# A change to a kernel

A Trainium2 kernel in raw Bass. Each change is traced through the code before it is run; then its result is given, and at the end why.

## The inputs

From the reference program:

~~~python
D_MODEL = 2048
BATCH = 1
SEQ = 256
DEPTH = 2
N_EVEN = (DEPTH + 1) // 2
N_ODD = DEPTH // 2
EPS = 1e-6
DA_WIDTH = D_MODEL // 2
DA_HEADS = 8
DA_HEAD_DIM = DA_WIDTH // DA_HEADS // 2
DA_V_DIM = 2 * DA_HEAD_DIM
ROPE_DIM = DA_HEAD_DIM // 4
ROPE_THETA = 500000.0
Q_BLOCK = 128
RW_WIDTH = D_MODEL // 2
RW_HEAD = 64
RW_HEADS = RW_WIDTH // RW_HEAD
DECAY_LORA = 64
AAA_LORA = 64
GATE_LORA = 32
RW_IN = 3 * RW_WIDTH + DECAY_LORA + AAA_LORA + GATE_LORA
RW_GN_EPS = 64e-5
EVEN_IN = 3 * DA_WIDTH + RW_IN
EVEN_OUT = DA_WIDTH + RW_WIDTH
HG_EXPAND = 128
HG_HEADS = D_MODEL // HG_EXPAND
HG_HEAD_DIM = D_MODEL // HG_HEADS
HG_CHUNK = 64
ODD_IN = 4 * D_MODEL
FFN_HIDDEN = -(-8 * D_MODEL // (3 * 256)) * 256
kernel_name = "hybrid_diffattn_rwkv7_hgrn2_swiglu"
_drawn_inputs = setup_inputs
def setup_inputs(seed: int = 0) -> dict:
    key = jax.random.key(seed)
    ks = iter(list(jax.random.split(key, 32)))
    nrm = lambda shape, scale: jax.random.normal(next(ks), shape, jnp.float32) * scale
    gain = lambda shape: 1.0 + nrm(shape, 0.02)
    D = D_MODEL
    return {
        "x": nrm((BATCH, SEQ, D), 1.0),
        "attn_norm_g": gain((DEPTH, D)),
        "ffn_norm_g": gain((DEPTH, D)),
        "final_norm_g": gain((D,)),
        "even_w_in": nrm((N_EVEN, D, EVEN_IN), D ** -0.5),
        "even_w_out": nrm((N_EVEN, EVEN_OUT, D), EVEN_OUT ** -0.5),
        "da_lambda": nrm((N_EVEN, 4, DA_HEAD_DIM), 0.1),
        "da_subln_g": gain((N_EVEN, DA_V_DIM)),
        "rw_mu": jax.random.uniform(next(ks), (N_EVEN, RW_IN), jnp.float32),
        "rw_w0": jax.random.uniform(next(ks), (N_EVEN, RW_WIDTH), jnp.float32, minval=-6.5, maxval=-1.5),
        "rw_w_up": nrm((N_EVEN, DECAY_LORA, RW_WIDTH), 0.1 * DECAY_LORA ** -0.5),
        "rw_a0": nrm((N_EVEN, RW_WIDTH), 0.1),
        "rw_a_up": nrm((N_EVEN, AAA_LORA, RW_WIDTH), 0.5 * AAA_LORA ** -0.5),
        "rw_g_up": nrm((N_EVEN, GATE_LORA, RW_WIDTH), GATE_LORA ** -0.5),
        "rw_k_k": 0.85 + nrm((N_EVEN, RW_WIDTH), 0.02),
        "rw_k_a": gain((N_EVEN, RW_WIDTH)),
        "rw_r_k": nrm((N_EVEN, RW_HEADS, RW_HEAD), 0.1),
        "rw_ln_w": gain((N_EVEN, RW_WIDTH)),
        "rw_ln_b": nrm((N_EVEN, RW_WIDTH), 0.01),
        "odd_w_in": nrm((N_ODD, D, ODD_IN), D ** -0.5),
        "odd_w_out": nrm((N_ODD, D, D), D ** -0.5),
        "hg_lower_bound": nrm((DEPTH, D), 1.0),
        "hg_norm_g": gain((N_ODD, HG_HEAD_DIM)),
        "ffn_w_gate": nrm((DEPTH, D, FFN_HIDDEN), D ** -0.5),
        "ffn_w_up": nrm((DEPTH, D, FFN_HIDDEN), D ** -0.5),
        "ffn_w_down": nrm((DEPTH, FFN_HIDDEN, D), FFN_HIDDEN ** -0.5),
    }
def setup_inputs(seed=0):
    import zlib
    import numpy as np
    out = dict(_drawn_inputs(seed))
    spreads = {}
    factors = {'ffn_norm_g': 2.744,
     'final_norm_g': 2.94,
     'da_subln_g': 3.776,
     'rw_w_up': 8.0,
     'rw_a0': 2.874,
     'rw_k_k': 7.378,
     'rw_k_a': 5.749,
     'rw_ln_w': 6.233,
     'rw_ln_b': 8.0,
     'hg_norm_g': 7.559}
    for name, (base, spread) in spreads.items():
        noise = np.random.default_rng([zlib.crc32(name.encode()), seed]).standard_normal(out[name].shape)
        drawn = base * np.exp(spread * noise) if base else spread * noise
        out[name] = __import__('jax').numpy.asarray(drawn.astype(out[name].dtype))
    for name, factor in factors.items():
        out[name] = (out[name] * factor).astype(out[name].dtype)
    return out
~~~

## The kernel

This version passes the check below. Parts that the changes do not touch are left out, as marked.

~~~python
from contextlib import ExitStack
import math
import numpy as np
import concourse.bass as bass
from concourse import mybir
F32 = mybir.dt.float32
F32R = mybir.dt.float32r
ACT = mybir.ActivationFunctionType
ALU = mybir.AluOpType
AX = mybir.AxisListType
P = 128
D = 2048
T = 256
KT = D // P
NRW = 8
NHG = 16
# ... lines 17 to 21 left out
HALF = KT // 2
LEVELS = 7
# ... lines 24 to 31 stand in the diff
C_CAUSAL = C_SIN + T
C_HALF = C_CAUSAL + 3 * P
# ... lines 34 to 36 left out
C_END = C_QUART + P
P_MU, P_W0, P_A0, P_KK, P_KA, P_RK = 0, 3, 4, 5, 6, 7
NPAR = 8
# ... lines 40 to 44 left out
def shape_constants():
    c = np.zeros((P, C_END), np.float32)
    i = np.arange(P)
# ... lines 48 to 57 stand in the diff
        m = (s // (2 * b) == t // (2 * b)) & ((s // b) % 2 == 0) & ((t // b) % 2 == 1)
        quarters = lambda a: np.concatenate([a[q:q + 32, q:q + 32] for q in range(0, P, 32)])
# ... lines 60 to 62 left out
        if l == 0:
            c[:, C_LOW0:C_LOW0 + 32] = quarters(m.T)
            c[:, C_IDQ:C_IDQ + 32] = quarters(np.eye(P))
# ... lines 66 to 69 left out
    inv = (1.0 / (np.float32(500000.0) ** (np.arange(0, 16, 2, dtype=np.float32) / np.float32(16)))).astype(np.float32)
    ang = (np.arange(T, dtype=np.float32)[None, :] * inv[:, None]).astype(np.float32)
    c[:, C_COS:C_COS + T] = 1.0
    for comp in range(2):
# ... lines 74 to 80 stand in the diff
    return c
def build(nc, xT, w_even, w_even_out, w_odd, w_odd_out, w_gu, w_down, consts, gains, par, par_ln, wa_up, g_up, out):
    with ExitStack() as ctx:
# ... lines 84 to 94 left out
        cst = sb("constants_sb", [P, C_END])
# ... lines 96 to 100 left out
        arena = sb("arena", [P, ARENA])
# ... lines 102 to 112 left out
        def flat(ap):
            return ap.rearrange("p a b -> p (a b)")
        def bc(ap, n):
            return ap.unsqueeze(1).broadcast_to([P, n, ap.shape[1]])
        r3 = take(3, T + 1)
        d3 = take(3, T)
        xm = take(3, T)
# ... lines 120 to 124 left out
        e2 = take(2, P)
        AR = take(2, 2, P)
        bk = take(2, T)
# ... lines 128 to 144 left out
        rn = take(T)
# ... lines 146 to 148 left out
        sgl = take(T)
        wa = take(P)
        gu = take(P)
        pj = take(NPAR)
        pln = take(2)
        aqk = take(2, T)
        av = take(T)
        aro = take(2, T)
        qk = take(2, T)
# ... lines 158 to 190 left out
        nsq = take(4, T)
        nss = take(T)
# ... lines 193 to 202 stand in the diff
        nlam = small[:, 7:8]
        lamt = small[:, 8:12]
        omka = small[:, 12:13]
# ... lines 206 to 222 left out
        def bank(b, n=1):
            return pm[:, b * 512:(b + n) * 512]
# ... lines 225 to 228 left out
        evac_done = sem("product_evacuated")
        half_added = sem("main_part_added")
        S = {}
# ... lines 232 to 248 left out
        def waits(eng, count, *names):
            for name in names:
                eng.wait_ge(S[name], count)
# ... lines 252 to 260 left out
            def high(self, act, half):
                ks = slice(half * HALF, half * HALF + HALF)
                act.wait_ge(landed[self.raw], self.loads * 16)
                act.wait_ge(half_done, 2 * self.n + half + 1)
                act.activation(wh[:, self.res, ks], raw[:, self.raw, ks], ACT.Copy).then_inc(high_done, 1)
            def low(self, dve, half):
                ks = slice(half * HALF, half * HALF + HALF)
                dve.wait_ge(high_done, 2 * self.n + half + 1)
                dve.tensor_tensor(wl[:, self.res, ks], raw[:, self.raw, ks],
                                  wh[:, self.res, ks].bitcast(F32), ALU.subtract).then_inc(low_done, 1)
# ... lines 271 to 337 left out
        ODD_EARLY = 4
        ODD_FIRST = ODD_EARLY + 1
# ... lines 340 to 345 left out
        for layer in range(2):
# ... lines 347 to 351 left out
            if layer == 0:
                ODD = n
                ODD_OUT = ODD + 4 * NHG
                n = ODD_OUT + KT + 1
        TOTAL = n
# ... lines 357 to 412 left out
        even_dst = [r3[:, 0, 1:], r3[:, 1, 1:], r3[:, 2, 1:], aqk[:, 0], aqk[:, 1], av]
        @block.gpsimd
        def _(pool):
            def scale(n, dst, done):
                evacuated(pool, n)
                pool.tensor_tensor(dst, dst, nrs, ALU.mult).then_inc(S[done], 1)
            def add_squares(m, rounds):
                pool.memset(nss, 0.0).then_inc(S["sq_sum"], 1)
                with pool.Fori(0, rounds) as i:
                    for u in range(4):
                        pool.wait_ge(S["sq"], m * KT + 4 * i + u + 1)
# ... lines 424 to 433 stand in the diff
                    pool.tensor_tensor(Xb[:, l % 2], Ld, bc(half_mask(l), 4), ALU.mult).then_inc(S["rw_X"], 1)
                pool.wait_ge(S["rw_TT"], 9 * j + 5)
                pool.wait_ge(S["rw_TQ"], 5 * j + 5)
                for out, rows, which, parts in ((T11, HALVES[0], 0, 2), (Tf, slice(0, P), 1, 4)):
                    pool.tensor_tensor(out[rows].rearrange("p n (a b) -> p n a b", a=parts),
                                       TT[rows, :, which].unsqueeze(2).broadcast_to([rows.stop, 4, parts, 32]),
                                       cst[rows, C_QUART:C_QUART + 32 * parts].rearrange("p (a b) -> p a b", a=parts).unsqueeze(1).broadcast_to([rows.stop, 4, parts, 32]),
                                       ALU.mult).then_inc(S["rw_Tf"], 1)
            def ffn(layer):
                pool.wait_ge(S["norm_rstd"], 2 + 2 * layer)
                first = FB * layer
                for m, (gate_up, down) in zip(PASSES, FFN[layer]):
                    with pool.Fori(0, m // 2) as i:
                        for b in range(2):
                            scale(Block(gate_up + 2 * b, i, 4).n, gate32[:, b], "gate_scaled")
# ... lines 449 to 459 left out
            waits(pool, NRW + 1, "rw_end", "at_end")
# ... lines 461 to 473 left out
        def _(act):
            def norm(m):
                act.wait_ge(S["sq_total"], m + 1)
                act.activation(nrs, bank(0)[:, 0:T], ACT.Ln, bias=c_eps, scale=1.0 / D).then_inc(S["norm_ln"], 1)
                act.wait_ge(S["norm_ln"], m + 1)
                act.activation(nrs, nrs, ACT.Exp, scale=-0.5).then_inc(S["norm_rstd"], 1)
            def high_part(k, gain):
                act.activation(hh[:, k], x[:, k], ACT.Copy, scale=gain).then_inc(S["h_high"], 1)
            waits(act, 1, "credits")
            act.preload_act_table_set("natural_log_exp_and_others")
            act.dma_start(wa, wa_up[0]).then_inc(S["rw_par"], 16)
            act.dma_start(pj, par[0]).then_inc(S["rw_par"], 16)
            act.dma_start(gu[0:32], g_up[0]).then_inc(S["rw_late"], 16)
            act.dma_start(pln, par_ln[0]).then_inc(S["rw_late"], 16)
# ... lines 488 to 497 left out
            def squares(qs):
                for q in qs:
                    act.activation(sq_all[:, 4 * q:4 * q + 4], x[:, 4 * q:4 * q + 4], ACT.Square).then_inc(S["sq"], 4)
# ... lines 501 to 515 left out
            act.activation(thw[0:64], xm[0:64, 0], ACT.Tanh).then_inc(S["low_acts"], 1)
            act.activation(thw[64:128], xm[64:128, 0], ACT.Copy).then_inc(S["low_acts"], 1)
            act.activation(sgl[0:32], xm[0:32, 1], ACT.Sigmoid).then_inc(S["low_acts"], 1)
# ... lines 519 to 546 stand in the diff
                if more:
                    waits(act, j + 1, "rw_rk", "rw_t1", "rw_kk", "rw_sq", "rw_a")
                    act.dma_start(wa, wa_up[j + 1]).then_inc(S["rw_par"], 16)
                    act.dma_start(pj, par[j + 1]).then_inc(S["rw_par"], 16)
# ... lines 551 to 554 left out
                def z_copy(l):
                    act.wait_ge(S["rw_Z"], 6 * j + l)
                    if l < LEVELS - 1:
                        act.activation(flat(Zs), bank(1)[:, 0:P], ACT.Copy).then_inc(S["rw_Zs"], 1)
                    else:
                        act.activation(flat(Zh)[HALVES[1]], bank(1)[HALVES[1], 0:256], ACT.Copy).then_inc(S["rw_Zs"], 1)
# ... lines 561 to 571 left out
                act.activation(flat(avn), bank(4)[:, 0:256], ACT.Copy).then_inc(S["at_vn"], 1)
# ... lines 573 to 579 left out
                for q in range(2):
                    act.activation(on[:, q], bank(5)[:, q * P:(q + 1) * P], ACT.Square, accum_out=ass[:, q:q + 1]).then_inc(S["at_ss"], 1)
                act.wait_ge(S["at_ss"], 2 * j + 2)
                act.activation(aln, ass, ACT.Ln, scale=1.0 / P, bias=c_eps).then_inc(S["at_ln"], 1)
                act.wait_ge(S["at_ln"], j + 1)
                act.activation(ars, aln, ACT.Exp, scale=-0.5, bias=c_ln08).then_inc(S["at_rs"], 1)
# ... lines 586 to 588 left out
                act.activation(flat(kbn), bank(5)[:, 0:256], ACT.Copy).then_inc(S["rw_kbn"], 1)
# ... lines 590 to 592 left out
                act.activation(nR[:, 0], bank(5)[:, 256:384], ACT.Copy, scale=-1.0).then_inc(S["rw_nR0"], 1)
                act.wait_ge(S["rw_U0"], j + 1)
                act.activation(Us[:, 0], bank(5)[:, 384:512], ACT.Copy).then_inc(S["rw_Us0"], 1)
                act.wait_ge(S["rw_R1"], j + 1)
                act.activation(nR[:, 1], bank(1)[:, 0:P], ACT.Copy, scale=-1.0).then_inc(S["rw_nR1"], 1)
# ... lines 598 to 603 stand in the diff
                act.activation(yrs, yvar, ACT.Ln, scale=1.0 / 64, bias=c_gn).then_inc(S["rw_yln"], 1)
                act.wait_ge(S["rw_yln"], j + 1)
                act.activation(yrs, yrs, ACT.Exp, scale=-0.5).then_inc(S["rw_yrs"], 1)
                act.preload_act_table_set("sigmoid_and_others")
# ... lines 608 to 621 stand in the diff
                at_end = base + KT == TOTAL
                if norm is None:
# ... lines 624 to 629 left out
                for k in range(KT):
# ... lines 631 to 636 left out
                    act.activation(nsq[:, k % 4], x[:, k], ACT.Square).then_inc(S["sq"], 1)
                    if at_end:
                        act.activation(x_gain[:, k], x[:, k], ACT.Copy, scale=gn[:, G_FIN + k:G_FIN + k + 1]).then_inc(S["x_gained"], 1)
# ... lines 640 to 680 left out
            def odd_step(h, last=False):
# ... lines 682 to 708 left out
                act.activation(ars, aln, ACT.Exp, scale=-0.5).then_inc(S["hg_rs"], 1)
# ... lines 710 to 729 left out
            for f in range(KT):
# ... lines 731 to 741 left out
                act.activation(nsq[:, f % 4], x[:, f], ACT.Square).then_inc(S["sq"], 1)
# ... lines 743 to 745 left out
        def _(dve):
            def low_part(k, gain):
                dve.scalar_tensor_tensor(hl[:, k], x[:, k], gain, hh[:, k].bitcast(F32), ALU.mult, ALU.subtract).then_inc(S["h_low"], 1)
            dve.sem_inc(low_done, 2 * RAW)
            for name in ("rw_end", "at_end", "hg_end"):
                dve.sem_inc(S[name], 1)
            dve.memset(c_eps, EPS)
# ... lines 753 to 758 stand in the diff
                Block(LOWRANK + n, narrow=True).result(dve)
                dve.tensor_scalar(dst, acc[n][:, 0:T], 1.0, None, ALU.mult).then_inc(evac_done, 1)
# ... lines 761 to 769 left out
            raw_sum(0, r3[:, low_home[0], 1:])
# ... lines 771 to 774 left out
            dve.tensor_tensor(sq_all[:, 0:8], sq_all[:, 0:8], sq_all[:, 8:16], ALU.add).then_inc(S["sq_sum"], 8)
            Block(LOWRANK + 3).low(dve, 0)
            dve.wait_ge(S["sq_sum"], 8)
            dve.tensor_tensor(sq_all[:, 0:4], sq_all[:, 0:4], sq_all[:, 4:8], ALU.add).then_inc(S["sq_sum"], 4)
            dve.wait_ge(S["sq_sum"], 12)
            dve.tensor_tensor(sq_all[:, 0:2], sq_all[:, 0:2], sq_all[:, 2:4], ALU.add).then_inc(S["sq_sum"], 2)
            dve.wait_ge(S["sq_sum"], 14)
            dve.tensor_tensor(nss, sq_all[:, 0], sq_all[:, 1], ALU.add).then_inc(S["sq_sum"], 3)
# ... lines 783 to 785 left out
            dve.memset(r3[:, :, 0:1], 0.0).then_inc(S["dve_once"], 1)
# ... lines 787 to 789 left out
            dve.wait_ge(evac_done, 5)
            dve.wait_ge(S["dve_once"], 2)
            for n in range(2):
# ... lines 793 to 795 left out
                dve.tensor_tensor(d3[:, n], home[:, 0:T], home[:, 1:], ALU.subtract).then_inc(S["dve_once"], 1)
                dve.wait_ge(S["dve_once"], 2 * n + 4)
                dve.scalar_tensor_tensor(xm[:, n], d3[:, n], gn[:, G_MUW + n:G_MUW + n + 1], home[:, 1:],
                                         ALU.mult, ALU.add).then_inc(S["low_mixed"], 1)
# ... lines 800 to 803 left out
            dve.tensor_tensor(homl, gn[:, G_LB1:G_LB1 + 16], gn[:, G_LB0:G_LB0 + 16], ALU.subtract).then_inc(S["lam_dve"], 1)
# ... lines 805 to 809 left out
            dve.tensor_tensor(lamt[:, 0:1], lamt[:, 3:4], lamt[:, 2:3], ALU.subtract).then_inc(S["lam_dve"], 1)
            dve.wait_ge(S["lam_dve"], 4)
            dve.tensor_scalar(nlam, lamt[:, 0:1], -LAM_INIT, None, ALU.add).then_inc(S["lam_dve"], 1)
            dve.wait_ge(S["lam_dve"], 5)
            def residual(this, k, count):
                a, b = this.result(dve)
# ... lines 816 to 821 stand in the diff
                def evacuate(u):
                    if not more and u >= 0:
                        residual(Block(EVEN_OUT + u, kt=KT - 2), u, u + 1)
                        return
# ... lines 826 to 847 stand in the diff
                dve.wait_ge(S["rw_b"], 2 * j + 2)
# ... lines 849 to 867 stand in the diff
                dve.tensor_tensor(otmp, rn, rn, ALU.mult).then_inc(S["rw_prep"], 1)
                dve.wait_ge(S["rw_prep"], 9 * j + 5)
                dve.scalar_tensor_tensor(otmp, otmp, -0.5, d3[:, 2], ALU.mult, ALU.mult).then_inc(S["rw_prep"], 1)
                dve.wait_ge(S["rw_prep"], 9 * j + 6)
                dve.scalar_tensor_tensor(otmp, otmp, 1.5, rn, ALU.add, ALU.mult).then_inc(S["rw_prep"], 1)
                dve.wait_ge(S["rw_prep"], 9 * j + 7)
                dve.tensor_tensor(d3[:, 1], d3[:, 1], otmp, ALU.mult).then_inc(S["rw_prep"], 1)
                dve.wait_ge(S["rw_prep"], 9 * j + 8)
# ... lines 876 to 882 stand in the diff
                dve.wait_ge(S["rw_ebm"], j + 1)
                dve.tensor_tensor(scl, ebm, e1[:, 0, P:P + 1], ALU.mult).then_inc(S["rw_scl"], 1)
                tri = bc(cst[:, C_TRI:C_TRI + 2 * P], 2)
# ... lines 886 to 896 stand in the diff
                dve.tensor_tensor(TT[:, :, 1], bc(cst[:, C_IDQ:C_IDQ + 32], 4), TT[:, :, 1], ALU.subtract).then_inc(S["rw_TQ"], 1)
                dve.wait_ge(S["rw_TQ"], 5 * j + 1)
                dve.transpose(TT[:, :, 0], TT[:, :, 1]).then_inc(S["rw_TT"], 1)
                def level(l):
                    dve.wait_ge(S["rw_TXT"], 6 * j + l)
                    if l < LEVELS - 2:
                        dve.tensor_tensor(TT[:, :, 0], TT[:, :, 0], bank(0)[:, 0:P].rearrange("p (n c) -> p n c", n=4), ALU.subtract).then_inc(S["rw_TT"], 1)
# ... lines 904 to 915 left out
                for c in range(2):
                    dve.tensor_tensor(prob[:, c], bank(4 + c)[:, 0:384], cst[:, C_CAUSAL:C_HALF], ALU.add).then_inc(S["at_sm"], 1)
# ... lines 918 to 934 left out
                for q, cols in ((0, slice(0, P)), (1, slice(P, 3 * P))):
                    dve.scalar_tensor_tensor(wq[:, cols], prob[:, 0, cols], asum[:, 2 * q:2 * q + 1], wq[:, cols], ALU.mult, ALU.add).then_inc(S["at_w"], 1)
# ... lines 937 to 958 left out
                dve.tensor_tensor(ml[:, j], atmp, mh[:, j].bitcast(F32), ALU.subtract).then_inc(S["at_end"], 1)
                low(12)
# ... lines 961 to 966 stand in the diff
                dve.wait_ge(S["rw_ymean"], 2 * j + 1)
                dve.tensor_scalar(ymean, ymean, 1.0 / 64, None, ALU.mult).then_inc(S["rw_ymean"], 1)
                dve.wait_ge(S["rw_ymean"], 2 * j + 2)
                dve.tensor_tensor(yc, y4, ymean.unsqueeze(2).broadcast_to([P, 4, 64]), ALU.subtract).then_inc(S["rw_yc"], 1)
                dve.wait_ge(S["rw_bonus"], j + 1)
# ... lines 972 to 981 stand in the diff
                dve.tensor_tensor(otmp, yT, bank(1)[:, 0:T], ALU.mult).then_inc(S["rw_out"], 1)
# ... lines 983 to 985 left out
                dve.tensor_tensor(ml[:, NRW + j], otmp, mh[:, NRW + j].bitcast(F32), ALU.subtract).then_inc(S["rw_end"], 1)
            dve.wait_ge(S["lam_act"], 2)
            dve.tensor_scalar(homl, hlb, -1.0, 1.0, ALU.mult, ALU.add)
            dve.wait_ge(S["consts_in"], 16)
            for u in range(2, 5):
# ... lines 991 to 996 stand in the diff
            def square(base, kt=KT, norm=None, gain=None):
                def one(k, u, this, ahead):
                    residual(this, k, k + 1 + first)
# ... lines 1000 to 1004 left out
                first = added[0]
                added[0] += KT
                at_end = base + KT == TOTAL
                with dve.Fori(0, KT // 4 - at_end) as i:
# ... lines 1009 to 1012 left out
            def ffn(layer, gain):
                first = FB * layer
                for m, (gate_up, down) in zip(PASSES, FFN[layer]):
                    with dve.Fori(0, m // 2) as i:
                        for b in range(2):
# ... lines 1018 to 1029 left out
                            dve.tensor_tensor(ml[:, 2 * i + b], hid32[:, b], mh[:, 2 * i + b].bitcast(F32), ALU.subtract).then_inc(S["hid_done"], 1)
# ... lines 1031 to 1037 left out
            dve.sem_inc(evac_done, 1)
# ... lines 1039 to 1054 left out
            def odd_step(h, last=False):
                def low(half):
                    Block(ODD + 4 + half // 2, h, 4).low(dve, half % 2)
# ... lines 1058 to 1136 left out
                dve.tensor_tensor(ml[:, h], htmp, mh[:, h].bitcast(F32), ALU.subtract).then_inc(S["hg_end"], 1)
# ... lines 1138 to 1149 left out
            residual(Block(ODD_OUT + ODD_EARLY - 1, kt=KT - 1), ODD_EARLY - 1, added[0] + ODD_EARLY)
            Block(ODD_OUT + ODD_EARLY - 1).wait_evacuated(dve)
            dve.sem_inc(evac_done, 1)
            for n in range(ODD_OUT + ODD_FIRST, ODD_OUT + ODD_FIRST + 2):
                for half in range(2):
                    Block(n).low(dve, half)
            Block(ODD_OUT + ODD_EARLY).wait_half(dve, 1)
            for f in range(ODD_EARLY):
                Block(ODD_OUT + f).wait_evacuated(dve)
# ... lines 1159 to 1168 stand in the diff
                if f in (1, 3):
                    ahead.low(dve, f // 2)
            added[0] += KT
# ... lines 1172 to 1174 left out
            for k in range(0, KT, 4):
                dve.tensor_tensor(x[:, k:k + 4], x_gain[:, k:k + 4], bc(nrs, 4), ALU.mult).then_inc(S["h32"], 4)
        @block.tensor
        def _(pe):
# ... lines 1179 to 1192 left out
            pe.sem_inc(evac_done, 2)
# ... lines 1194 to 1203 left out
            def even_step(j, block, more=True):
                done = [0]
                def dense(n):
                    for part in range(done[0] // HALF, (done[0] + n - 1) // HALF + 1):
                        ks = range(max(done[0], part * HALF) % KT, (min(done[0] + n, part * HALF + HALF) - 1) % KT + 1)
                        b = block(part * HALF // KT)
                        if more:
                            b.run(pe, ks, hs)
                        elif ks[0] < KT - 2:
                            if ks[0] >= HALF:
                                pe.wait_ge(S["rw_end"], NRW)
                            Block(b.n, kt=KT - 2).run(pe, range(ks[0], min(ks[-1] + 1, KT - 2)), ms, [k for k in range(KT) if k not in TAIL])
                    done[0] += n
                if not isinstance(j, int) or j > 0:
                    pe.wait_ge(S["rw_bv"], j)
                pe.wait_ge(S["at_end"], j + 1)
                pe.wait_ge(S["low_acts"], 3)
# ... lines 1221 to 1237 stand in the diff
                    last = pe.matmul(bank(n // 2)[:, (n % 2) * 256:(n % 2) * 256 + 256], bk[rows, 0, cols],
# ... lines 1239 to 1251 stand in the diff
                    last = pe.matmul(bank(4 + c)[:, P:3 * P], qk[rows, 0, P:T], qk[rows, 1], start=True, stop=True)
                last.then_inc(S["at_s"], 1)
                def z(l):
                    pe.wait_ge(S["rw_TT"], 9 * j + l)
                    if l == LEVELS - 1:
                        for n in range(4):
                            last = pe.matmul(bank(1)[64:P, 64 * n:64 * n + 64], LTR[0:64, n, 64:P], T11[0:64, n], start=True, stop=True)
                        last.then_inc(S["rw_Z"], 1)
                        return
                    if l == LEVELS - 2:
                        for n in range(4):
                            for q in (0, 2):
                                r = QUARTERS[q]
                                last = pe.matmul(bank(1)[QUARTERS[q + 1], 32 * n:32 * n + 32], LTR[r, n, QUARTERS[q + 1]], TT[r, n, 0], start=True, stop=True)
                        last.then_inc(S["rw_Z"], 1)
                        return
                    pe.wait_ge(S["rw_X"], 4 * j + l)
                    for n in range(4):
                        for r in QUARTERS:
                            last = pe.matmul(bank(1)[r, 32 * n:32 * n + 32], Xb[r, l % 2, n], TT[r, n, 0], start=True, stop=True)
                    last.then_inc(S["rw_Z"], 1)
                def txt(l):
                    pe.wait_ge(S["rw_Zs"], 6 * j + l)
                    pe.wait_ge(S["rw_TQ"], 5 * j + min(l, LEVELS - 2))
                    if l == LEVELS - 1:
                        pe.wait_ge(S["rw_TT"], 9 * j + 8)
                        for n in range(4):
                            last = pe.matmul(bank(0)[0:64, 64 * n:64 * n + 64], Zh[64:P, n], Tf[64:P, n, 64:P], start=True, stop=True)
                        last.then_inc(S["rw_TXT"], 1)
                        return
                    if l == LEVELS - 2:
                        low, high = QUARTERS[1], QUARTERS[3]
                        for n in range(4):
                            at = slice(P + 32 * n, P + 32 * n + 32)
                            pe.matmul(bank(0)[low, 32 * n:32 * n + 32], TT[low, n, 1], Zs[low, n], start=True, stop=True)
                            pe.matmul(bank(0)[QUARTERS[2], at], Zs[high, n], TT[high, n, 1], start=True, stop=True)
                            last = pe.matmul(bank(0)[QUARTERS[0], at], Zs[low, n], TT[low, n, 1], start=True, stop=True)
                        last.then_inc(S["rw_TXT"], 1)
                        return
                    for n in range(4):
                        for r in QUARTERS:
                            last = pe.matmul(bank(0)[r, 32 * n:32 * n + 32], TT[r, n, 1], Zs[r, n], start=True, stop=True)
                    last.then_inc(S["rw_TXT"], 1)
# ... lines 1295 to 1300 left out
                pe.wait_ge(evac_done, 6 * j + 10)
# ... lines 1302 to 1305 left out
                txt(2)
# ... lines 1307 to 1310 left out
                dense(4)
                z(3)
                dense(3)
                txt(3)
                waits(pe, j + 1, "at_wt", "at_vn")
                pe.matmul(bank(5)[:, 0:P], wt[:, 0:P], avn[:, 0], start=True, stop=True)
                pe.matmul(bank(5)[:, P:2 * P], wt[:, P:2 * P], avn[:, 0], start=True, stop=False)
                pe.matmul(bank(5)[:, P:2 * P], wt[:, 2 * P:3 * P], avn[:, 1], start=False, stop=True).then_inc(S["at_o"], 1)
                dense(3)
# ... lines 1320 to 1333 stand in the diff
                z(6)
                waits(pe, 2 * j + 2, "rw_KTR")
# ... lines 1336 to 1339 left out
                dense(3)
                txt(6)
                dense(3)
# ... lines 1343 to 1362 left out
                dense(2)
# ... lines 1364 to 1367 left out
                dense(2)
# ... lines 1369 to 1372 left out
                    pe.matmul(o, KTR[:, 2 * h + 1, P:2 * P], Vn[:, 1, v], start=False, stop=False, skip_group_check=True)
                    last = pe.matmul(o, LTR[:, 2 * h + 1, P:2 * P], Us[:, 1, v], start=False, stop=True, skip_group_check=True)
# ... lines 1375 to 1381 stand in the diff
                    last = transposed(bank(1)[:, 256 + c * P:256 + (c + 1) * P], flat(yc)[:, c * P:(c + 1) * P])
# ... lines 1383 to 1387 left out
            even_step(7, even_block(7), more=False)
# ... lines 1389 to 1412 left out
            waits(pe, NRW + 1, "rw_end", "at_end")
# ... lines 1414 to 1430 left out
            def odd_step(h, last=False):
                def dense(first, end):
                    for part in range(first // HALF, 0 if last else (end - 1) // HALF + 1):
                        ks = range(max(first, part * HALF) % KT, (min(end, part * HALF + HALF) - 1) % KT + 1)
                        Block(ODD + 4 + part * HALF // KT, h, 4).run(pe, ks, hs)
# ... lines 1436 to 1494 left out
def kernel(x, attn_norm_g, ffn_norm_g, final_norm_g, even_w_in, even_w_out, da_lambda, da_subln_g, rw_mu, rw_w0,
# ... lines 1496 to 1534 left out
    par_ln = np.stack([columns(rw_ln_w[0]), columns(rw_ln_b[0])], 2).transpose(1, 0, 2)
    wa_up = np.concatenate([a(rw_w_up[0]), a(rw_a_up[0])], 0).reshape(P, NRW, P).transpose(1, 0, 2)
    g_up = a(rw_g_up[0]).reshape(32, NRW, P).transpose(1, 0, 2)
# ... lines 1538 to 1549 left out
~~~

## The check

Each version is built for the chip and then run in the instruction-level simulator with its race detector on. The run must end, and the outputs must be finite and agree with the reference within bounds. A version can fail by a data race, a semaphore race, a deadlock, NaN or inf, wrong values, a read of memory that it has not written, or a refusal by the build. The simulator fills memory that was never written with NaN and refuses most reads of bytes that still belong to an earlier tile.

## Change 1, to the kernel above

~~~diff
--- before.py
+++ after.py
@@ -24,8 +24,8 @@
 LAM_INIT = 0.8 - 0.6 * math.exp(0.0)
 NEG_EXP_HALF = -math.exp(-0.5)
 LOG_SHIFT = 24
-C_ONES, C_HEAD, C_ROT = 0, 128, 256
-C_ID = 384
+C_ONES, C_HEAD = 0, 128
+C_ID = 256
 C_TRI = C_ID + P
 C_COS = C_TRI + 2 * P
 C_SIN = C_COS + T
@@ -48,10 +48,6 @@
     c[:, C_ID:C_ID + P] = np.eye(P)
     c[:, C_ONES:C_ONES + P] = 1.0
     c[:, C_HEAD:C_HEAD + P] = (i[:, None] // 64 == i[None, :] // 64)
-    for comp in range(2):
-        for d in range(8):
-            c[64 * comp + d + 8, C_ROT + 64 * comp + d] = -1.0
-            c[64 * comp + d, C_ROT + 64 * comp + d + 8] = 1.0
     s, t = i[:, None], i[None, :]
     for l in range(LEVELS):
         b = 1 << l
@@ -74,7 +70,7 @@
         for half in range(2):
             r = 64 * comp + 8 * half
             c[r:r + 8, C_COS:C_COS + T] = np.cos(ang)
-            c[r:r + 8, C_SIN:C_SIN + T] = np.sin(ang)
+            c[r:r + 8, C_SIN:C_SIN + T] = (2 * half - 1) * np.sin(ang)
     low = np.where(i[None, :] <= i[:, None], 0.0, -1e30)
     c[:, C_CAUSAL:C_CAUSAL + P] = low
     c[:, C_CAUSAL + 2 * P:C_CAUSAL + 3 * P] = low
@@ -193,10 +189,10 @@
         ident = cst[:, C_ID:C_ID + P]
         ones = cst[:, C_ONES:C_ONES + P]
         head_ones = cst[:, C_HEAD:C_HEAD + P]
-        rot = cst[:, C_ROT:C_ROT + P]
         def half_mask(l):
             at = C_HALF + 32 * (l + (l > 1))
             return cst[:, at:at + 32]
+        SWAP = [*range(8, 16), *range(8), *range(16, 32)]
         HALVES = (slice(0, 64), slice(64, P))
         QUARTERS = [slice(q, q + 32) for q in range(0, P, 32)]
         c_eps, c_gn, c_ln08, c_shift = (small[:, i:i + 1] for i in range(4))
@@ -424,10 +420,6 @@
                         pool.wait_ge(S["sq_sum"], m * (KT + 1) + 4 * i + u + 1)
                         pool.tensor_tensor(nss, nss, nsq[:, u], ALU.add).then_inc(S["sq_sum"], 1)
             def even_step(j, more=True):
-                pool.wait_ge(evac_done, 6 * j + 9)
-                pool.wait_ge(S["at_end"], j + 1)
-                for c in range(2):
-                    pool.tensor_tensor(qk[:, c], aqk[:, c], cst[:, C_COS:C_COS + T], ALU.mult).then_inc(S["at_cos"], 1)
                 pool.wait_ge(S["rw_L"], 4 * j + 4)
                 for l in range(1, LEVELS - 2):
                     pool.wait_ge(S["rw_Z"], 6 * j + max(l - 2, 0))
@@ -519,28 +511,35 @@
             act.wait_ge(S["lam_dve"], 1)
             act.activation(hlb, homl, ACT.Sigmoid).then_inc(S["lam_act"], 1)
             act.wait_ge(S["low_acts"], 3)
+            def late_loads(j):
+                waits(act, j, "rw_yTs", "rw_g")
+                act.dma_start(gu[0:32], g_up[j]).then_inc(S["rw_late"], 16)
+                act.dma_start(pln, par_ln[j]).then_inc(S["rw_late"], 16)
+            def key_squares(j):
+                act.wait_ge(S["rw_xk"], j + 1)
+                act.activation(d3[:, 2], xm[:, 1], ACT.Square, scale=pj[:, P_KK:P_KK + 1]).then_inc(S["rw_sq"], 1)
             def even_step(j, block, more=True):
                 def high(half):
                     block(half // 2).high(act, half % 2)
-                high(2)
                 act.wait_ge(S["rw_za"], j + 1)
                 act.activation(lw, bank(5)[:, 0:T], ACT.Sigmoid, bias=pj[:, P_W0:P_W0 + 1]).then_inc(S["rw_sig"], 1)
                 act.activation(ag, bank(0)[:, 0:T], ACT.Sigmoid, bias=pj[:, P_A0:P_A0 + 1]).then_inc(S["rw_a"], 1)
-                act.wait_ge(S["rw_xv"], j + 1)
-                act.activation(d3[:, 2], xm[:, 1], ACT.Square, scale=pj[:, P_KK:P_KK + 1]).then_inc(S["rw_sq"], 1)
+                high(2)
                 act.preload_act_table_set("natural_log_exp_and_others")
-                high(3)
                 act.wait_ge(S["rw_b"], 2 * j + 2)
                 act.wait_ge(S["rw_mid"], 2 * j + 2)
                 for c in range(2):
                     act.activation(e1[:, c], b_sum[:, c], ACT.Exp, bias=nbm[:, c:c + 1]).then_inc(S["rw_e1"], 1)
                     act.activation(e2[:, c], b_sum[:, c, 1:], ACT.Exp, bias=pbm[:, c:c + 1], scale=-1.0).then_inc(S["rw_e2"], 1)
                 act.activation(ebm, pbm[:, 1:2], ACT.Exp).then_inc(S["rw_ebm"], 1)
-                high(4)
                 act.wait_ge(S["rw_ssmax"], j + 1)
                 act.activation(rn, d3[:, 2], ACT.Ln, scale=2.0 ** LOG_SHIFT).then_inc(S["rw_ssln"], 1)
                 act.wait_ge(S["rw_ssln"], j + 1)
                 act.activation(rn, rn, ACT.Exp, scale=-0.5, bias=c_shift).then_inc(S["rw_rn"], 1)
+                if j > 0:
+                    late_loads(j)
+                high(3)
+                high(4)
                 act.wait_ge(S["rw_vt"], j + 1)
                 act.activation(flat(Vn), bank(4)[:, 256:512], ACT.Copy).then_inc(S["rw_vn"], 1)
                 high(5)
@@ -598,6 +597,8 @@
                 act.wait_ge(S["rw_U1"], j + 1)
                 act.activation(Us[:, 1], bank(2)[:, 0:P], ACT.Copy).then_inc(S["rw_Us1"], 1)
                 high(13)
+                if more:
+                    key_squares(j + 1)
                 act.wait_ge(S["rw_yc"], j + 1)
                 act.activation(ysq, yc, ACT.Square).then_inc(S["rw_ysq"], 1)
                 act.wait_ge(S["rw_yvar"], j + 1)
@@ -608,14 +609,11 @@
                 act.wait_ge(S["rw_yT"], j + 1)
                 act.wait_ge(S["rw_late"], 32 * j + 32)
                 act.activation(yT, bank(1)[:, 256:512], ACT.Identity, scale=pln[:, 0:1], bias=pln[:, 1:2]).then_inc(S["rw_yTs"], 1)
-                if more:
-                    waits(act, j + 1, "rw_yTs", "rw_g")
-                    act.dma_start(gu[0:32], g_up[j + 1]).then_inc(S["rw_late"], 16)
-                    act.dma_start(pln, par_ln[j + 1]).then_inc(S["rw_late"], 16)
             for u in range(2, 5):
                 for half in range(2):
                     Block(EVEN + u + 2).high(act, half)
             act.preload_act_table_set("sigmoid_and_others")
+            key_squares(0)
             for j in range(NRW):
                 even_step(j, even_block(j), more=j < NRW - 1)
             def square(base, norm=None, gain=None):
@@ -753,6 +751,9 @@
             dve.memset(c_gn, GN_EPS)
             dve.memset(c_ln08, math.log(1.0 - LAM_INIT))
             dve.memset(ones, 1.0)
+            for t in (gu, sgl):
+                dve.memset(t[32:64], 0.0)
+                dve.memset(t[64:P], 0.0)
             dve.memset(c_shift, LOG_SHIFT / 2 * math.log(2.0)).then_inc(S["credits"], 1)
             dve.wait_ge(S["gains_in"], 16)
             def raw_sum(n, dst):
@@ -816,6 +817,29 @@
                 dve.tensor_tensor(x[:, k], x[:, k], a, ALU.add).then_inc(half_added, 1)
                 dve.wait_ge(half_added, count)
                 dve.tensor_tensor(x[:, k], x[:, k], b, ALU.add).then_inc(evac_done, 1)
+            def swap(j, c):
+                dve.wait_ge(evac_done, 6 * j + 8 + c)
+                dve.stream_shuffle(aro[:, c], aqk[:, c], SWAP).then_inc(S["at_rot"], 1)
+            def turn(j, c):
+                dve.tensor_tensor(qk[:, c], aqk[:, c], cst[:, C_COS:C_COS + T], ALU.mult).then_inc(S["at_cos"], 1)
+                dve.wait_ge(S["at_rot"], 2 * j + c + 1)
+                dve.tensor_tensor(aro[:, c], aro[:, c], cst[:, C_SIN:C_SIN + T], ALU.mult).then_inc(S["at_sin"], 1)
+                dve.wait_ge(S["at_sin"], 2 * j + c + 1)
+                dve.wait_ge(S["at_cos"], 2 * j + c + 1)
+                dve.tensor_tensor(qk[:, c], qk[:, c], aro[:, c], ALU.add).then_inc(S["at_qk"], 1)
+            def mixed(j, c, name):
+                dve.scalar_tensor_tensor(xm[:, c], d3[:, c], pj[:, P_MU + c:P_MU + c + 1], r3[:, c, 1:],
+                                         ALU.mult, ALU.add).then_inc(S[name], 1)
+            def shifts(j):
+                dve.wait_ge(evac_done, 6 * j + 7)
+                dve.wait_ge(S["rw_par"], 32 * j + 32)
+                dve.tensor_scalar(omka, pj[:, P_KA:P_KA + 1], -1.0, 1.0, ALU.mult, ALU.add).then_inc(S["rw_prep"], 1)
+                dve.tensor_tensor(d3, r3[:, :, 0:T], r3[:, :, 1:], ALU.subtract).then_inc(S["rw_prep"], 1)
+                dve.wait_ge(S["rw_prep"], 9 * j + 2)
+                mixed(j, 1, "rw_xk")
+                mixed(j, 0, "rw_xr")
+                dve.wait_ge(S["rw_xk"], j + 1)
+                dve.tensor_scalar(d3[:, 1], xm[:, 1], pj[:, P_KK:P_KK + 1], None, ALU.mult).then_inc(S["rw_kk"], 1)
             def even_step(j, block, more=True):
                 def low(half):
                     block(half // 2).low(dve, half % 2)
@@ -826,22 +850,13 @@
                     if 0 <= u < 3:
                         dve.wait_ge(S["rw_xv"], j + 1)
                     elif u in (3, 4):
-                        dve.wait_ge(S["at_rot"], j + 1)
+                        dve.wait_ge(S["at_rot"], 2 * j + 2)
                         dve.wait_ge(S["at_cos"], 2 * j + 2)
                     block(u).evacuate(dve, even_dst[u])
-                dve.wait_ge(evac_done, 6 * j + 7)
                 dve.wait_ge(S["rw_end"], j + 1)
-                dve.wait_ge(S["rw_par"], 32 * j + 32)
-                dve.tensor_scalar(omka, pj[:, P_KA:P_KA + 1], -1.0, 1.0, ALU.mult, ALU.add).then_inc(S["rw_prep"], 1)
-                dve.tensor_tensor(d3, r3[:, :, 0:T], r3[:, :, 1:], ALU.subtract).then_inc(S["rw_prep"], 1)
-                dve.wait_ge(S["rw_prep"], 9 * j + 2)
-                for c, name in ((1, "rw_xk"), (0, "rw_xr"), (2, "rw_xv")):
-                    dve.scalar_tensor_tensor(xm[:, c], d3[:, c], pj[:, P_MU + c:P_MU + c + 1], r3[:, c, 1:],
-                                             ALU.mult, ALU.add).then_inc(S[name], 1)
                 dve.wait_ge(S["rw_sig"], j + 1)
                 dve.tensor_scalar(lw, lw, NEG_EXP_HALF, None, ALU.mult).then_inc(S["rw_prep"], 1)
-                waits(dve, j + 1, "rw_xk", "rw_xr", "rw_xv")
-                dve.tensor_scalar(d3[:, 1], xm[:, 1], pj[:, P_KK:P_KK + 1], None, ALU.mult).then_inc(S["rw_kk"], 1)
+                waits(dve, j + 1, "rw_xk", "rw_xr", "rw_xv", "rw_kk")
                 dve.wait_ge(S["rw_prep"], 9 * j + 3)
                 for c in range(2):
                     dve.tensor_tensor_scan(b_sum[:, c, 1:], ones, lw[:, c * P:(c + 1) * P], 0.0, ALU.mult, ALU.add).then_inc(S["rw_b"], 1)
@@ -849,19 +864,16 @@
                 mid = b_sum[:, :, P // 2]
                 dve.tensor_scalar(nbm, mid, -1.0, None, ALU.mult).then_inc(S["rw_mid"], 1)
                 dve.tensor_scalar(pbm, mid, 1.0, None, ALU.mult).then_inc(S["rw_mid"], 1)
+                waits(dve, j + 1, "rw_ss", "rw_sq")
+                dve.tensor_scalar(d3[:, 2], bank(2)[:, 0:T], 1e-24, None, ALU.max).then_inc(S["rw_ssmax"], 1)
                 evacuate(-1)
                 low(2)
-                waits(dve, j + 1, "rw_ss", "rw_sq")
-                dve.tensor_scalar(d3[:, 2], bank(2)[:, 0:T], 1e-24, None, ALU.max).then_inc(S["rw_ssmax"], 1)
                 dve.wait_ge(S["rw_a"], j + 1)
                 dve.wait_ge(S["rw_prep"], 9 * j + 1)
                 dve.tensor_scalar(d3[:, 0], ag, pj[:, P_KA:P_KA + 1], omka, ALU.mult, ALU.add).then_inc(S["rw_t1"], 1)
                 dve.wait_ge(S["rw_t1"], j + 1)
                 dve.tensor_tensor(d3[:, 0], d3[:, 0], xm[:, 1], ALU.mult).then_inc(S["rw_prep"], 1)
                 dve.wait_ge(S["rw_prep"], 9 * j + 4)
-                low(3)
-                dve.wait_ge(S["rw_e2"], 2 * j + 2)
-                dve.tensor_tensor(bk[:, 1], d3[:, 0], flat(e2), ALU.mult).then_inc(S["rw_kt"], 1)
                 dve.wait_ge(S["rw_e1"], 2 * j + 2)
                 dve.tensor_tensor(AR[:, :, 1], xm[:, 0].rearrange("p (c t) -> p c t", c=2), e1[:, :, 1:], ALU.mult).then_inc(S["rw_rt"], 1)
                 waits(dve, j + 1, "rw_rn", "rw_kk")
@@ -876,7 +888,10 @@
                 dve.tensor_tensor(AR[:, :, 0], d3[:, 1].rearrange("p (c t) -> p c t", c=2), e1[:, :, 0:P], ALU.mult).then_inc(S["rw_at"], 1)
                 dve.tensor_tensor(d3[:, 2], d3[:, 1], ag, ALU.mult).then_inc(S["rw_prep"], 1)
                 dve.wait_ge(S["rw_prep"], 9 * j + 9)
+                dve.wait_ge(S["rw_e2"], 2 * j + 2)
                 dve.tensor_tensor(bk[:, 0], d3[:, 2], flat(e2), ALU.mult).then_inc(S["rw_bt"], 1)
+                low(3)
+                dve.tensor_tensor(bk[:, 1], d3[:, 0], flat(e2), ALU.mult).then_inc(S["rw_kt"], 1)
                 evacuate(0)
                 low(4)
                 dve.scalar_tensor_tensor(rkb, xm[:, 0], pj[:, P_RK:P_RK + 1], d3[:, 0], ALU.mult, ALU.mult).then_inc(S["rw_rk"], 1)
@@ -886,11 +901,7 @@
                 dve.wait_ge(S["rw_m1"], j + 1)
                 for n in range(2):
                     dve.tensor_tensor(LTR[:, 2 * n:2 * n + 2], bank(n).rearrange("p (a b) -> p a b", a=2), tri, ALU.mult).then_inc(S["rw_LTR"], 1)
-                dve.wait_ge(S["at_rot"], j + 1)
-                dve.tensor_tensor(aro, bank(3).rearrange("p (a b) -> p a b", a=2), bc(cst[:, C_SIN:C_SIN + T], 2), ALU.mult).then_inc(S["at_sin"], 1)
-                dve.wait_ge(S["at_sin"], j + 1)
-                dve.wait_ge(S["at_cos"], 2 * j + 2)
-                dve.tensor_tensor(qk, qk, aro, ALU.add).then_inc(S["at_qk"], 1)
+                turn(j, 1)
                 dve.wait_ge(S["rw_L"], 4 * j + 4)
                 dve.tensor_tensor(TT[:, :, 1], Ld, bc(half_mask(0), 4), ALU.mult).then_inc(S["rw_T0"], 1)
                 dve.wait_ge(S["rw_T0"], j + 1)
@@ -961,6 +972,10 @@
                 level(6)
                 waits(dve, j + 1, "rw_S", "rw_scl")
                 dve.scalar_tensor_tensor(S0, bank(1)[:, P:2 * P], scl, head_ones, ALU.mult, ALU.mult).then_inc(S["rw_S0"], 1)
+                if more:
+                    shifts(j + 1)
+                    swap(j + 1, 0)
+                    turn(j + 1, 0)
                 dve.wait_ge(S["rw_y"], j + 1)
                 y4 = bank(2)[:, 256:512].rearrange("p (a b) -> p a b", a=4)
                 dve.reduce_sum(ymean, y4, AX.X).then_inc(S["rw_ymean"], 1)
@@ -972,10 +987,14 @@
                 dve.tensor_tensor(rkb, bank(0)[:, 0:T], xm[:, 2], ALU.mult).then_inc(S["rw_bv"], 1)
                 dve.wait_ge(S["rw_ysq"], j + 1)
                 dve.reduce_sum(yvar, ysq, AX.X).then_inc(S["rw_yvar"], 1)
+                if more:
+                    mixed(j + 1, 2, "rw_xv")
                 waits(dve, j + 1, "rw_yrs", "rw_yc")
                 dve.tensor_tensor(yc, yc, yrs.unsqueeze(2).broadcast_to([P, 4, 64]), ALU.mult).then_inc(S["rw_yn"], 1)
                 evacuate(4)
                 low(13)
+                if more:
+                    swap(j + 1, 1)
                 waits(dve, j + 1, "rw_yTs", "rw_bv")
                 dve.tensor_tensor(yT, yT, rkb, ALU.add).then_inc(S["rw_sum"], 1)
                 waits(dve, j + 1, "rw_sum", "rw_g")
@@ -991,6 +1010,12 @@
                 Block(EVEN + u + 2).low(dve, 0)
                 Block(EVEN + u, narrow=True).evacuate(dve, even_dst[u])
                 Block(EVEN + u + 2).low(dve, 1)
+                if u == 2:
+                    shifts(0)
+                    mixed(0, 2, "rw_xv")
+            swap(0, 0)
+            turn(0, 0)
+            swap(0, 1)
             for j in range(NRW):
                 even_step(j, even_block(j), more=j < NRW - 1)
             added = [KT]
@@ -1159,10 +1184,12 @@
                 dve.tensor_tensor(x[:, f], x[:, f], bank(f)[:, 0:T], ALU.add).then_inc(S["tail_added"], 1)
             ahead = Block(ODD_OUT + ODD_FIRST + 2)
             for f in range(KT):
-                if f >= ODD_EARLY:
+                if f == 1:
+                    residual(Block(ODD_OUT + ODD_FIRST), ODD_EARLY, added[0] + ODD_EARLY + 1)
+                if f > ODD_EARLY:
                     n = ODD_OUT + ODD_FIRST + f - ODD_EARLY
                     residual(Block(n), f, added[0] + f + 1)
-                    for half in range(2 if f > ODD_EARLY else 0):
+                    for half in range(2):
                         Block(n + 2).low(dve, half)
                 dve.wait_ge(S["h_high"], 3 * KT + f + 1)
                 low_part(f, gn[:, G_FFN1 + f:G_FFN1 + f + 1])
@@ -1221,17 +1248,14 @@
                 pe.wait_ge(S["rw_par"], 32 * j + 32)
                 pe.matmul(bank(5)[:, 0:T], wa[0:64], thw[0:64], start=True, stop=True)
                 pe.matmul(bank(0)[:, 0:T], wa[64:128], thw[64:128], start=True, stop=True).then_inc(S["rw_za"], 1)
-                pe.wait_ge(evac_done, 6 * j + 9)
-                pe.matmul(bank(3), rot, flat(aqk), start=True, stop=True).then_inc(S["at_rot"], 1)
-                dense(16)
                 pe.wait_ge(S["rw_sq"], j + 1)
                 pe.matmul(bank(2)[:, 0:T], head_ones, d3[:, 2], start=True, stop=True).then_inc(S["rw_ss"], 1)
                 pe.wait_ge(S["rw_xv"], j + 1)
                 for c in range(2):
                     last = transposed(bank(4)[:, 256 + c * P:256 + (c + 1) * P], xm[:, 2, c * P:(c + 1) * P])
                 last.then_inc(S["rw_vt"], 1)
-                dense(16)
-                waits(pe, j + 1, "rw_at", "rw_bt", "rw_rt", "rw_kt", "rw_sig", "rw_a")
+                dense(32)
+                waits(pe, j + 1, "rw_at", "rw_bt", "rw_rt", "rw_sig", "rw_a")
                 hc = [(h, c) for h in range(2) for c in range(2)]
                 for n, (h, c) in enumerate(hc):
                     rows, cols = slice(64 * h, 64 * h + 64), slice(c * P, (c + 1) * P)
@@ -1239,13 +1263,14 @@
                                      AR[rows, c].rearrange("p a b -> p (a b)"), start=True, stop=True)
                 last.then_inc(S["rw_m1"], 1)
                 dense(8)
-                waits(pe, j + 1, "at_sin", "rw_ssmax")
+                waits(pe, j + 1, "rw_kt", "rw_ssmax")
                 for n, (h, c) in enumerate(hc):
                     rows, cols = slice(64 * h, 64 * h + 64), slice(c * P, (c + 1) * P)
                     last = pe.matmul(bank(2 + n // 2)[:, (n % 2) * 256:(n % 2) * 256 + 256], bk[rows, 1, cols],
                                      AR[rows, c].rearrange("p a b -> p (a b)"), start=True, stop=True)
                 last.then_inc(S["rw_m2"], 1)
-                waits(pe, j + 1, "rw_vn", "at_qk")
+                pe.wait_ge(S["rw_vn"], j + 1)
+                pe.wait_ge(S["at_qk"], 2 * j + 2)
                 for c in range(2):
                     rows = slice(64 * c, 64 * c + 64)
                     pe.matmul(bank(4 + c)[:, 0:P], qk[rows, 0, 0:P], qk[rows, 1, 0:P], start=True, stop=True)
@@ -1320,14 +1345,14 @@
                 z(4)
                 dense(3)
                 txt(4)
+                dense(3)
+                z(5)
+                dense(3)
+                txt(5)
                 pe.wait_ge(S["at_on"], j + 1)
                 for q in range(2):
                     last = transposed(bank(4)[:, q * P:(q + 1) * P], on[:, q])
                 last.then_inc(S["at_oT"], 1)
-                dense(3)
-                z(5)
-                dense(3)
-                txt(5)
                 transposed(bank(5)[:, 0:P], bk[:, 1, 0:P])
                 transposed(bank(5)[:, P:2 * P], bk[:, 0, 0:P]).then_inc(S["rw_kbT"], 1)
                 dense(3)
@@ -1375,7 +1400,7 @@
                 last.then_inc(S["rw_y"], 1)
                 pe.matmul(bank(0)[:, 0:T], head_ones, rkb, start=True, stop=True).then_inc(S["rw_bonus"], 1)
                 pe.wait_ge(S["rw_late"], 32 * j + 32)
-                pe.matmul(bank(1)[:, 0:T], gu[0:32], sgl[0:32], start=True, stop=True).then_inc(S["rw_g"], 1)
+                pe.matmul(bank(1)[:, 0:T], gu, sgl, start=True, stop=True).then_inc(S["rw_g"], 1)
                 dense(KT * 6 - done[0])
                 pe.wait_ge(S["rw_yn"], j + 1)
                 for c in range(2):
~~~

### Trace

1. Hunks, in order.
 - Constants: `C_ROT` and its matrix go, `C_ID` moves to 256, and the first half of `C_SIN` turns negative. `rot` goes and `SWAP` comes.
 - Pool: the `qk` cosine products and their waits are removed.
 - Act: new `late_loads` and `key_squares`. The square into `d3[:, 2]` moves, the `high` calls shift, and `gu`/`pln` loads move one step later.
 - DVE: memsets of `gu` and `sgl` rows 32 to 127; new `swap`, `turn`, `mixed`, `shifts`; `kt` moves after `bt`; next-step work is pulled into the tail of step j; a step-0 prologue is added; one residual in the odd tail is moved.
 - PE: the rotation matmul goes, `rw_kt` is waited before m2, `at_qk` now counts two per step, the `at_oT` transposes move, and the gate matmul uses all 128 rows.

2. Rotation values. The old matrix gave out[d] = -in[d+8] and out[d+8] = in[d] for d below 8. `SWAP` gives out[d] = in[d+8] and out[d+8] = in[d], and the factor `(2 * half - 1)` is -1 for half 0 and +1 for half 1. Rows 16 to 31 shuffle to themselves. Outside rows 0 to 15 and 64 to 79 the sine table is zero from `np.zeros`, so those lanes add zero. The numbers match. A list of 32 entries applied per 32-partition group serves comp 0 and comp 1 alike.

3. Constants layout. Later offsets all derive from `C_ID`, so they move together by 128. The DMA that fills `cst` is left out; nothing is concluded about its bounds.

4. Full-height gate matmul. Rows 32 to 63 and 64 to 127 of `gu` and `sgl` are zeroed before the `credits` increment on the same in-order queue. Act waits `waits(act, 1, "credits")` before it issues the `gu` DMA, and PE waits `rw_late` and `low_acts`, so both writers precede the read. The products of the added rows are zero. Whether another arena view covers those rows is in left-out lines.

5. `late_loads(j)`. The initial two DMAs bring `rw_late` to 32; step 1 brings it to 64, step 7 to 256, matching `32 * j + 32`. The overwrite of `gu` waits `rw_g` at j, that of `pln` waits `rw_yTs` at j. Both belong to step j-1, so there is no cycle, and the old readers are done.

6. `at_rot`, `at_cos`, `at_sin`, `at_qk`. Step j raises each by two: c=0 by the prologue or previous tail, c=1 by `swap(j, 1)` and `turn(j, 1)`. The waits are `2 * j + c + 1` and PE's `2 * j + 2`: 2 at j=0, 8 at j=3, 16 at j=7. `swap` waits evac_done 8+c at j=0. Counts agree.

7. `rw_prep`. `shifts(0)` gives 2 and `lw` gives 3, matching `9 * j + 3`; the remaining six reach 9. `shifts(1)` then waits for 11, which is 9 plus its own two. Consistent.

8. Now `d3[:, 2]`. It is written by `dve.tensor_tensor(d3, r3[:, :, 0:T], r3[:, :, 1:], ALU.subtract)` as the value stream's shift difference. Its reader is `mixed(j, 2, "rw_xv")`, whose second operand is `d3[:, c]` with c=2. The square overwrites the same bytes: `act.activation(d3[:, 2], xm[:, 1], ACT.Square, ...)`.
 The old order was guarded by `act.wait_ge(S["rw_xv"], j + 1)`, raised by that very reader. The new guard is `act.wait_ge(S["rw_xk"], j + 1)`, raised by `mixed(j, 1, ...)`, two mixes earlier. Does anything else order the read before the square?

9. Step 0. DVE runs mixed 1 (`rw_xk` to 1), mixed 0, the wait, the `kk` product, then `mixed(0, 2, "rw_xv")`. Act runs the `high` calls of blocks EVEN+4 to EVEN+6, then `key_squares(0)`. The printed `high` waits only `landed` and `half_done`. The DVE `low` calls for EVEN+4 both stand before `shifts(0)` at u=2, so the work shown does not carry the c=2 mix to Act. No printed wait in `key_squares(0)` covers the read of `d3[:, 2]`. The two engines have independent streams, so the Act write and the DVE read are unordered: a write-after-read race, though the long run of `high` calls may keep them apart in time.

10. Later steps, for j=0 going into step 1. DVE issues `shifts(1)` after `rw_S0`, raising `rw_xk` to 2. Act, after `high(13)`, passes its wait for 2 and writes the square of the scaled key into `d3[:, 2]`. Only then does Act issue `ysq`, raising `rw_ysq` to 1. DVE waits `rw_ysq` at 1, does `yvar`, and then runs `mixed(1, 2, "rw_xv")`. Act is strict FIFO, so the read there follows the square by this chain: it is ordered the wrong way, and `xm[:, 2]` becomes mu times the squares plus v. The same happens at step 4 and step 7. That alone gives wrong, finite outputs, through `rw_vt` and the bonus product.

11. Other moves.
 - `xm[:, 2]` of step j is read by the `rw_bv` product before `mixed(j + 1, 2)` on the same queue.
 - PE's `rw_ss` matmul reads `d3[:, 2]` after `rw_sq`, and `ssmax` rewrites it after `rw_ss`.
 - `bk[:, 1]` is now written after m1's operand, and m2 waits `rw_kt`.
 - The evacuations of `aqk` wait `at_rot` and `at_cos` at `2 * j + 2`.
 - The `pj` reload waits `rw_rk`, which follows `mixed(j, 2)` on DVE.
 No fault in these.

12. Ranking. The missing `rw_xv` wait produces two symptoms: the unordered pair in the step-0 prologue, met first, and a certain wrong value from step 1 on. A detector that works from ordering reports the first before any output is compared. If it judges only actual overlap, the wrong values remain. The forecast is a data race on `d3[:, 2]` between Act's `key_squares` and DVE's `mixed(0, 2)`, with wrong values as the second candidate.

Verdict before the run: it fails with a data race (chance of passing: 3 in 100).

### Result

The version failed with a data race.

~~~text
RaceCondition: Single-core race (core 0)
WRITE(arena) without proper synchronization with prior op READ(arena) which is DVE instruction #68, but this WRITE is only synchronized with DVE instructions through #65.
Prior Instruction I-4461 : DVE TensorScalarPtr out=[dt.float32@arena_set+2051:[[16273, 128], [1, 256]]] in=[dt.float32@arena_set+1283:[[16273, 128], [1, 256]], dt.float32@arena_set+11913:[[16273, 128], [1, 1]], dt.float32@arena_set+515:[[16273, 128], [1, 256]]] op0=AluOpType.mult reverse0=False op1=AluOpType.add reverse1=False apply_transpose=False is_tensor_scalar_addr=False is_scalar_tensor_tensor=True is_tensor_tensor_scan=False negate_second_output=False  update:S[rw_xv]++1
Current Instruction I-1755 : ACT Activation wait:S[rw_xk]>=1 out=[dt.float32@arena_set+1283:[[16273, 128], [1, 256]]] in=[dt.float32@arena_set+1795:[[16273, 128], [1, 256]], 0, dt.float32@arena_set+11916:[[16273, 128], [1, 1]], 0] func=ActivationFunctionType.Square  update:S[rw_sq]++1
Prior Instruction Traceback:
  File 
~~~

## Trying a fix

Step 9: `I-1755` squares into arena column 1283 (`d3[:, 2]`) after `rw_xk`>=1, DVE #65, while `I-4461`, #68, reads it. Waiting for `rw_xv` would deadlock step 10's tail through `rw_ysq`. `d3[:, 0]` is free after `rw_xr` until `rw_t1`, behind `rw_ss`; square and matmul move there.

~~~diff
--- before.py
+++ after.py
@@ -517,6 +517,6 @@
                 act.dma_start(pln, par_ln[j]).then_inc(S["rw_late"], 16)
             def key_squares(j):
-                act.wait_ge(S["rw_xk"], j + 1)
-                act.activation(d3[:, 2], xm[:, 1], ACT.Square, scale=pj[:, P_KK:P_KK + 1]).then_inc(S["rw_sq"], 1)
+                waits(act, j + 1, "rw_xk", "rw_xr")
+                act.activation(d3[:, 0], xm[:, 1], ACT.Square, scale=pj[:, P_KK:P_KK + 1]).then_inc(S["rw_sq"], 1)
             def even_step(j, block, more=True):
                 def high(half):
@@ -1250,5 +1250,5 @@
                 pe.matmul(bank(0)[:, 0:T], wa[64:128], thw[64:128], start=True, stop=True).then_inc(S["rw_za"], 1)
                 pe.wait_ge(S["rw_sq"], j + 1)
-                pe.matmul(bank(2)[:, 0:T], head_ones, d3[:, 2], start=True, stop=True).then_inc(S["rw_ss"], 1)
+                pe.matmul(bank(2)[:, 0:T], head_ones, d3[:, 0], start=True, stop=True).then_inc(S["rw_ss"], 1)
                 pe.wait_ge(S["rw_xv"], j + 1)
                 for c in range(2):
~~~

`mixed(j, 2, "rw_xv")` keeps its difference in `d3[:, 2]`. The square follows the only reader of `d3[:, 0]`, and DVE waits `rw_ss` and `rw_sq` before `rw_t1` overwrites it. Both awaited increments come from `shifts` without needing the square, so no cycle arises. The counts stay as they are. The remaining risk is a second fault in left-out lines, such as arena views over the zeroed rows of `gu` and `sgl`. Chance of passing: 85 in 100.

The patched version failed with a data race.

~~~text
RaceCondition: Single-core race (core 0)
WRITE(arena) without proper synchronization with prior op READ(arena) which is DVE instruction #165, but this WRITE is only synchronized with DVE instructions through #164.
Prior Instruction I-4667 : DVE TensorTensor wait:S[rw_bonus]>=1 out=[dt.float32@arena_set+4615:[[16273, 128], [1, 256]]] in=[dt.float32@mixer_banks_set:[[3072, 128], [1, 256]], dt.float32@arena_set+2051:[[16273, 128], [1, 256]]] op=AluOpType.mult  update:S[rw_bv]++1
[cut]
~~~

### A second try, on top of the first

The first fault no longer shows; one it hid does. `I-4667`, DVE #165, is the `rw_bv` product of step 0, reading `xm[:, 2]` at column 2051. The message is cut before the writer. From the printed lines it is `mixed(j + 1, 2, "rw_xv")` on DVE itself: `rw_yc` is #164, Act waits for it before `rw_ysq`, and DVE's wait on `rw_ysq` therefore covers #164 but not #165. The change pulled this mix ahead of the old wait on `rw_bv`, which stands after `low(13)`; step 11 wrongly trusted the queue. A repair can wait for `rw_bv` at `j + 1` before the mix. Waiting there keeps its early place. The other moved writes, in `shifts`, `swap` and `turn`, follow waits that cover their older readers.

~~~diff
--- before.py
+++ after.py
@@ -989,4 +989,5 @@
                 dve.reduce_sum(yvar, ysq, AX.X).then_inc(S["rw_yvar"], 1)
                 if more:
+                    dve.wait_ge(S["rw_bv"], j + 1)
                     mixed(j + 1, 2, "rw_xv")
                 waits(dve, j + 1, "rw_yrs", "rw_yc")
~~~

DVE has issued the `rw_bv` product before this wait, and its inputs need nothing from the mix, so the wait ends. It orders the read of `xm[:, 2]` before the overwrite in every step, and no count changes. The risk is a further fault later in the run, since the simulation had reached only the end of step 0: a left-out alias, or the moved residual in the odd tail. Chance of passing: 80 in 100.

The patched version passed the check.

The run confirms both repairs together; the patched version was not run on a chip. The first repair alone failed, and the second was not run alone. The square and the value difference no longer share bytes, which cures the first fault; the wait on `rw_bv` supplies the order that the detector asked for. The second message is cut before its writer, so the mix as the writer is read from the code; the pass with only this wait added supports it. Act now also waits for `rw_xr`, and DVE for the product. The wait on `rw_bv` stands under `if more`, as the mix does, so step 7 has neither.

## Why change 1 failed

The rule that decides the first fault, from the code and the message, is that a semaphore orders only what precedes its increment. Before the change, `act.wait_ge(S["rw_xv"], j + 1)` protected the square's destination.

The second fault has the same rule within one engine. The detector does not take queue order on DVE as covering an earlier read: a wait or an explicit drain has to cover it, and the wait on `rw_ysq` reaches back only through the instruction that raises `rw_yc`, #164. Before the change the next step's mix stood behind the wait on `rw_bv`.

A chip would be harmed by the first fault. From step 1 on, the square precedes `ysq` on Act, a strict FIFO engine by the Trainium skill's PSUM page, and DVE waits for `rw_ysq` before mixed 2. The value stream is then mixed with squares (not run). At step 0 it depends on timing. No run shows that a chip would be harmed by the second.

The trace in hindsight. Right outcome by the right cause; steps 8 and 9 decided it, and they hold. Recounted: `rw_prep` reaches 9 and then 11, `rw_late` 64 and 256, `at_rot` 2, 8 and 16. The result settles step 12's doubt: the detector reports the unordered pair at step 0. The wrong values of step 10 follow from the code but were not run; the patched version lacks them, since `d3[:, 2]` keeps the difference until mixed 2. Steps 3 and 4 left open the `cst` load and arena overlap, hidden in left-out lines; the patched version keeps both places. Step 11 closed the reuse of `xm[:, 2]` by queue order and found no fault; the first try's run contradicts that for this check, and the patched version passes with a wait on `rw_bv` there.

To carry over. When a producer is moved earlier and its wait is swapped for an earlier semaphore, or left behind, list every remaining reader of the destination bytes, those on the same engine too, since this check asks for them, and check that a semaphore waited for is raised at or after each; here one buffer still held an input for a later mix.
